# Hybrid SSD and gated-linear-attention block with a Strassen-multiplied feed-forward layer

A Trainium2 kernel in Tile, and a series of changes to it. Each change is traced through the code, then its result is given.

The kernel carries 512 tokens of width 1024 through a norm, an SSD branch in four groups, a gated linear attention branch in four heads, a gated merge, a feed-forward layer and a final norm. Weights come by DMA into `raw` tiles; `S` copies a rounded high part, `V` or `G` subtracts it to get the low part, and `TE` sums three products into PSUM tiles of the tags `mm` and `sm`, four slots each. The feed-forward down projection runs `strassen`, a generator of seven block products partly interleaved with the up projection, on operands that `combine` leaves in `ch` and `cl`. Waits between engines and DMA queues follow from the tiles that each instruction reads and writes, in code order; `ahead` shifts only the scheduling priority. A tile holds one of its tag's `bufs` slots from its first write until its last access, read or write, is done.

## The inputs

The reference program's inputs, by name, type and shape:

~~~text
x: float32 [1, 512, 1024]
p: float32 [1, 1, 512, 256]
mixer_norm: float32 [1, 1024]
w_in: float32 [1, 1024, 10288]
w_gla_gate: float32 [1, 16, 512]
b_gla_gate: float32 [1, 512]
gla_norm: float32 [1, 256]
w_ssm_conv: float32 [1, 4, 3072]
b_ssm_conv: float32 [1, 3072]
dt_bias: float32 [1, 32]
a_log: float32 [1, 32]
d_skip: float32 [1, 32]
ssm_norm: float32 [1, 2048]
w_branch_a: float32 [1, 1024, 1024]
w_branch_b: float32 [1, 2048, 1024]
w_out: float32 [1, 1024, 1024]
ffn_norm: float32 [1, 1024]
w_ffn_up: float32 [1, 1024, 5632]
w_ffn_conv: float32 [1, 3, 2816]
b_ffn_conv: float32 [1, 2816]
w_ffn_down: float32 [1, 2816, 1024]
ple_norm: float32 [1, 1024]
w_ple_gate: float32 [1, 1024, 1024]
w_ple_proj: float32 [1, 256, 1024]
final_norm: float32 [1024]
~~~

## The kernel

This version passes the check below. Parts that the changes do not touch are left out, as marked.

~~~python
from contextlib import ExitStack
import concourse.bass as bass
import concourse.tile as tile
from concourse import mybir
from concourse.masks import make_identity
from concourse._compat import with_exitstack
F32 = mybir.dt.float32
R = mybir.dt.float32r
AF = mybir.ActivationFunctionType
ALU = mybir.AluOpType
PSUM = bass.MemoryType.PSUM
P = 128
T = 512
NT = 4
D = 1024
KD = 8
EPS = 1e-6
GH = 4
GDV = 256
SG = 4
HPG = 8
FH = 2816
KF = FH // P
OFF_Q, OFF_K, OFF_V, OFF_G, OFF_ALR = 0, 512, 1024, 2048, 3072
OFF_Z = 3088
OFF_X = OFF_Z + 2048
OFF_DT = OFF_X + 3072
OFF_GA = OFF_DT + 32
OFF_GB = OFF_GA + 1024
TCARGS = dict(schedule_with_timeline_sim=True)
def f32(ap):
    return ap.bitcast(F32)
# ... lines 33 to 54 left out
):
    nc = tc.nc
    V, S, G, TE = nc.vector, nc.scalar, nc.gpsimd, nc.tensor
    cp = ctx.enter_context(tc.tile_pool(name="cp", bufs=1))
    wp = ctx.enter_context(tc.tile_pool(name="wp", bufs=1))
    hp = ctx.enter_context(tc.tile_pool(name="hp", bufs=1))
    rx = ctx.enter_context(ExitStack())
    rp = [rx.enter_context(tc.tile_pool(name="rp", bufs=1)), 2]
    pmm = ctx.enter_context(tc.tile_pool(name="pmm", bufs=1, space=PSUM))
    psm = ctx.enter_context(tc.tile_pool(name="psm", bufs=1, space=PSUM))
    def mm_ps(name):
        return pmm.tile([P, T], F32, tag="mm", name=name, bufs=4)
    def sm_ps(name):
        return psm.tile([P, T], F32, tag="sm", name=name, bufs=4)
    ident = cp.tile([P, P], F32, name="ident")
    make_identity(nc, ident)
    neghalf = cp.tile([P, 4], F32, name="neghalf")
    G.memset(neghalf, -0.5)
    cmask = cp.tile([P, P], F32, name="cmask")
    G.memset(cmask, 1.0)
    G.affine_select(
        out=cmask, in_=cmask, pattern=[[1, P]], compare_op=ALU.is_ge, fill=0.0,
        base=0, channel_multiplier=-1,
    )
    gmask = cp.tile([P, P], F32, name="gmask")
    G.memset(gmask, 1.0)
    G.affine_select(
        out=gmask, in_=gmask, pattern=[[1, P]], compare_op=ALU.is_ge, fill=0.0,
        base=0, channel_multiplier=-1,
    )
    G.memset(gmask[:64, 64:], 0.0)
    sel64 = cp.tile([64, 32], R, name="sel64")
    V.tensor_copy(sel64[0:32, :], ident[0:32, 0:32])
    V.tensor_copy(sel64[32:64, :], ident[32:64, 32:64])
    prm = cp.tile([P, 232], F32, name="prm")
    dsk = cp.tile([P, 32], F32, name="dsk")
    def load_params():
        nc.sync.dma_start(prm, params)
        nc.sync.dma_start(dsk, d_skip.to_broadcast([P, 32]))
    cw = prm[:, 0:96].rearrange("p (n k) -> p n k", k=4)
    cb = prm[:, 96:120]
# ... lines 96 to 102 left out
    def gain_bc(pool, name, src):
        t = pool.tile([P, D], F32, tag="gain", name=name, bufs=1)
        nc.sync.dma_start(t, src.to_broadcast([P, D]))
        return t
    nuid = [0]
    def uid():
        nuid[0] += 1
        return nuid[0]
    class ahead:
        def __init__(self, by=100000):
            self.by = by
        def __enter__(self):
            self.p = tc.cur_priority
            tc.cur_priority = self.p - self.by
        def __exit__(self, *a):
            tc.cur_priority = self.p
    def wload(parts, kt, ncols):
        raw = rp[0].tile([P, kt, ncols], F32, tag="raw", name=f"raw{uid()}", bufs=rp[1])
        c = 0
        for src in parts:
            n = src.shape[1]
            nc.sync.dma_start(
                raw[:, :, c : c + n], src.rearrange("(k p) n -> p k n", p=P)
            )
            c += n
        return raw
    def wsplit(raw, a, b, bufs=4, eng=V):
        u = uid()
        hi = wp.tile([P, a, b], R, tag="whi", name=f"whi{u}", bufs=bufs)
        lo = wp.tile([P, a, b], R, tag="wlo", name=f"wlo{u}", bufs=bufs)
        S.copy(hi, raw)
        eng.tensor_tensor(lo, raw, f32(hi), op=ALU.subtract)
        return hi, lo
    def mm3(ps, lh, ll, rh, rl, first, last):
        TE.matmul(ps, lhsT=lh, rhs=rh, start=first, stop=False)
        TE.matmul(ps, lhsT=lh, rhs=rl, start=False, stop=False)
        TE.matmul(ps, lhsT=ll, rhs=rh, start=False, stop=last)
    def proj_a(srcs, act, nk, emit, halves=False, raws=None):
        ah, al = act
        i = 0
# ... lines 143 to 163 left out
        while i < len(srcs):
# ... lines 165 to 185 left out
            i += n
    def proj_b(src, act, nk, emit, tail=False, split_last=False):
        pss = [mm_ps(f"pb{uid()}") for _ in range(NT)]
        ws = []
# ... lines 190 to 229 left out
    STEPS = (
# ... lines 231 to 238 left out
    def combine(pool, g2, ch, cl, j):
        t = pool.tile([P, 4, 256], F32, tag="cmb", name=f"cmb{uid()}", bufs=1)
        a1, a21, a22 = g2[:, :, :256], g2[:, 0, 256:], g2[:, 1, 256:]
        V.tensor_tensor(t[:, 0, :], a22, a21, op=ALU.subtract)
        V.tensor_tensor(t[:, 3, :], t[:, 0, :], a1[:, 0, :], op=ALU.add)
        V.tensor_tensor(t[:, 1, :], a1[:, 0, :], a21, op=ALU.subtract)
        V.tensor_tensor(t[:, 2, :], t[:, 3, :], a1[:, 1, :], op=ALU.subtract)
        for c, src in ((slice(0, 2), a1), (2, a22), (3, t[:, 0, :]), (slice(5, 7), t[:, 1:3, :])):
            S.copy(ch[:, c, j, :], src)
            V.tensor_tensor(cl[:, c, j, :], src, f32(ch[:, c, j, :]), op=ALU.subtract)
        S.activation(ch[:, 4, j, :], t[:, 3, :], AF.Copy, scale=-1.0)
        V.scalar_tensor_tensor(
            out=cl[:, 4, j, :], in0=t[:, 3, :], scalar=-1.0, in1=f32(ch[:, 4, j, :]),
            op0=ALU.mult, op1=ALU.subtract,
        )
    def weights(r, v, parts, kh):
        n = len(parts)
        if n < 3:
            raw = r[parts] = rp[0].tile([P, kh, 512], F32, tag="raw", name=f"raw{uid()}", bufs=rp[1])
            for i, q in enumerate(parts):
                blk = v[int(q[0]) - 1][:, :, 512 * int(q[1]) - 512 : 512 * int(q[1])]
                if i == 0:
                    nc.sync.dma_start(raw, blk)
                else:
                    nc.gpsimd.dma_start(raw, blk, accum_op=ALU.add)
            return raw
        raw, more = (r["11", "12"], "22") if n == 3 else (r["11", "12"], "21")
        if (more,) not in r:
            weights(r, v, (more,), kh)
        for k in range(0, kh, 2):
            q = slice(k, min(k + 2, kh))
            G.tensor_tensor(raw[:, q, :], raw[:, q, :], r[more,][:, q, :], op=ALU.add)
        return raw
    def strassen(src, ch, cl, kh, add):
        v = src.rearrange("(k two p) n -> two p k n", two=2, p=P)
        banks, r = {}, {}
        for n, (c, parts, b, th, h, sign) in enumerate(STEPS):
            with ahead():
                raw = r[parts] if parts in r else weights(r, v, parts, kh)
                ws = [wsplit(raw[:, k : min(k + 2, kh), :], min(2, kh - k), 512) for k in range(0, kh, 2)]
            new = b not in banks
            if new:
                banks[b] = [sm_ps(f"s{b}{uid()}") for _ in range(2)]
            for t in range(2):
                ps = banks[b][t]
                tok = slice(t * P, (t + 1) * P)
                for k in range(kh):
                    hi, lo = ws[k // 2]
                    a_h, a_l = ch[:, c, k, tok], cl[:, c, k, tok]
                    TE.matmul(ps, lhsT=a_h, rhs=hi[:, k % 2, :], start=new and k == 0, stop=False, skip_group_check=True)
                    TE.matmul(ps, lhsT=a_h, rhs=lo[:, k % 2, :], start=False, stop=False, skip_group_check=True)
                    TE.matmul(ps, lhsT=a_l, rhs=hi[:, k % 2, :], start=False, stop=k == kh - 1, skip_group_check=True)
                with ahead(50000):
                    add(2 * th + t, h, ps, sign, n)
            yield
    def rsqrt_mean(dst, ssq, inv, n):
        G.tensor_scalar(out=dst, in0=ssq, scalar1=inv, scalar2=EPS, op0=ALU.mult, op1=ALU.add)
        G.tensor_tensor(dst, dst, neghalf[:, :n], op=ALU.pow)
    class Norm:
        def __init__(self, pool, xt, name, tag="xn", bufs=2):
            self.x = [xt[:, :512], xt[:, 512:]]
            self.name = name
            xn = pool.tile([P, 2, 512], F32, tag=tag, name=name, bufs=bufs)
            self.xn = [xn[:, h, :] for h in range(2)]
            self.ss = cp.tile([P, 4], F32, tag="ss", name=name + "s", bufs=4)
            self.rs = cp.tile([P, 1], F32, tag="rs", name=name + "r", bufs=4)
            self.n = 0
        def square(self, h, a=0, b=512, eng=None):
            if eng is V:
                V.scalar_tensor_tensor(
                    out=self.xn[h][:, a:b], in0=self.x[h][:, a:b], scalar=1.0 / D, in1=self.x[h][:, a:b],
                    op0=ALU.mult, op1=ALU.mult, accum_out=self.ss[:, self.n : self.n + 1],
                )
            else:
                S.activation(self.xn[h][:, a:b], self.x[h][:, a:b], AF.Square, scale=D**-0.5, accum_out=self.ss[:, self.n : self.n + 1])
            self.n += 1
        def gather(self):
            n = self.n - 1
            V.tensor_scalar(
                out=self.ss[:, n : n + 1], in0=self.ss[:, n : n + 1],
                scalar1=EPS if n == 0 else self.ss[:, n - 1 : n], scalar2=None, op0=ALU.add,
            )
        def rstd(self):
            self.gather()
            G.tensor_tensor(self.rs, self.ss[:, self.n - 1 : self.n], neghalf[:, :1], op=ALU.pow)
        def scaled(self, gain, h):
            V.scalar_tensor_tensor(
                out=self.xn[h], in0=self.x[h], scalar=self.rs, in1=gain[:, 512 * h : 512 * h + 512],
                op0=ALU.mult, op1=ALU.mult,
            )
            return self.xn[h]
        def gained(self, gain, h):
            G.tensor_tensor(self.xn[h], self.x[h], gain[:, 512 * h : 512 * h + 512], op=ALU.mult)
        def scaled_gained(self, h, eng):
            if eng is V:
                V.tensor_scalar(out=self.xn[h], in0=self.xn[h], scalar1=self.rs, scalar2=None, op0=ALU.mult)
            else:
                S.activation(self.xn[h], self.xn[h], AF.Copy, scale=self.rs)
            return self.xn[h]
    def transpose_split(xn, dst, t, h, name):
        dh, dl = dst
        tok = slice(t * P, (t + 1) * P)
        ps = sm_ps(f"{name}{h}")
        for k in range(4):
            TE.transpose(ps[:, k * P : (k + 1) * P], xn[:, k * P : (k + 1) * P], ident)
        pv = ps.rearrange("p (k t) -> p k t", k=4)
        S.copy(dh[:, 4 * h : 4 * h + 4, tok], pv)
        V.tensor_tensor(
            dl[:, 4 * h : 4 * h + 4, tok], pv, f32(dh[:, 4 * h : 4 * h + 4, tok]), op=ALU.subtract
        )
    def norm_T(nm, gain, dst, t):
        nm.rstd()
        for h in range(2):
            transpose_split(nm.scaled(gain, h), dst, t, h, nm.name + "T")
    def new_hT(name):
        return (
            hp.tile([P, KD, T], R, tag="hTh", name=name + "h"),
            hp.tile([P, KD, T], R, tag="hTl", name=name + "l"),
        )
    hT = new_hT("h1")
    tiles0 = [16, 20, 0, 1]
    srcs0 = [w_in[:, OFF_X + ct * P : OFF_X + (ct + 1) * P] for ct in tiles0]
    with tc.tile_pool(name="xin", bufs=1, reuse_waits="tile") as xin:
        with ahead(200000):
            xts = [xin.tile([P, D], F32, name=f"xt{t}") for t in range(NT)]
            raw0 = [rp[0].tile([P, KD, 2 * P], F32, tag="raw", name=f"raw0_{i}", bufs=rp[1]) for i in range(2)]
            def load_x(t):
                nc.sync.dma_start(xts[t], x[t * P : (t + 1) * P, :])
            def load_w(i):
                nc.sync.dma_start(
                    raw0[i // 2][:, :, i % 2 * P : (i % 2 + 1) * P], srcs0[i].rearrange("(k p) n -> p k n", p=P)
                )
            load_x(0)
            g1 = gain_bc(xin, "g1", mixer_norm)
            load_x(1)
            load_w(0)
            load_x(2)
            load_w(1)
            load_x(3)
            load_w(2)
            load_w(3)
            nms = [Norm(xin, xts[t], f"xn{t}", bufs=4) for t in range(NT)]
            def sq(t):
                nms[t].square(0)
                nms[t].gather()
                nms[t].square(1, eng=V if t < 2 else None)
            def w0(i, eng=V):
                return wsplit(raw0[i // 2][:, :, i % 2 * P : (i % 2 + 1) * P], KD, P, eng=eng)
            sq(0)
            sq(1)
            norm_T(nms[0], g1, hT, 0)
            ws0 = [w0(0, G)]
            norm_T(nms[1], g1, hT, 1)
            for t in (2, 3):
                sq(t)
                ws0.append(w0(t - 1))
                for h in range(2):
                    nms[t].gained(g1, h)
                nms[t].rstd()
                for h in range(2):
                    transpose_split(nms[t].scaled_gained(h, V), hT, t, h, nms[t].name + "T")
            ws0.append(w0(3))
    load_params()
    mx = ctx.enter_context(ExitStack())
    ap_ = mx.enter_context(tc.tile_pool(name="accp", bufs=1, reuse_waits="tile"))
    accb = ap_.tile([P, KD, T], F32, name="accb")
    dx = ExitStack()
    dts = dx.enter_context(tc.tile_pool(name="dts", bufs=1, side="right"))
    alr = dts.tile([48, T], F32, name="alr")
    wgt = dts.tile([48, 512], F32, name="wgt")
    nc.sync.dma_start(wgt[32:48, :], w_gla_gate)
    qt = dts.tile([P, NT, P], F32, name="qt")
    ncsT = dts.tile([P, T], R, name="ncsT")
    cdb = dts.tile([P, NT, 32], F32, name="cdb")
    sx = ExitStack()
    sp = sx.enter_context(tc.tile_pool(name="sp", bufs=1, reuse_waits="tile"))
    sel = sp.tile([P, 2, HPG, P], R, name="sel")
    if True:
        pick = sp.tile([P, 2, P], F32, tag="S", name="pick", bufs=2)
        G.memset(pick, 0.0)
        for v in range(2):
            G.affine_select(
                out=pick[:, v, :], in_=pick[:, v, :], pattern=[[1, P]], compare_op=ALU.not_equal, fill=1.0,
                base=64 - 64 * v, channel_multiplier=-1,
            )
        G.memset(pick[64:65, 0, :64], 0.0)
        G.memset(pick[64:65, 0, 64:], 1.0)
        G.memset(pick[64:65, 1, :], 0.0)
        G.tensor_copy(sel[64:], pick[64:].unsqueeze(2).to_broadcast([64, 2, HPG, P]))
    def heads(ap, c0, g):
        return qt[:, c0, ap + 8 * g : ap + 8 * g + 8].unsqueeze(2).to_broadcast([P, 8, 64])
    def h8(ap):
        return ap.rearrange("p (j d) -> p j d", j=8)
    st = {}
    def ssd_tiles(g):
        Xg = sp.tile([P, NT, 512], F32, tag="Xg", name=f"Xg{g}", bufs=2)
        BT = sp.tile([P, T], F32, tag="BT", name=f"BT{g}", bufs=2)
        CT = sp.tile([P, T], F32, tag="CT", name=f"CT{g}", bufs=2)
        st.setdefault(g, {}).update(X=Xg, BT=BT, CT=CT)
    def ssd_proj(g, lo, hi, halves=False, raws=None):
        Xg, BT, CT = st[g]["X"], st[g]["BT"], st[g]["CT"]
        tiles = [16 + g, 20 + g] + [4 * g + i for i in range(4)]
        def emit(i, ps):
            i += lo
            ct = tiles[i]
            acc = sp.tile([P, T], F32, tag="acc", name=f"acc{ct}", bufs=2)
            S.activation(acc, ps, AF.Identity, scale=cw[:, ct, 3:4], bias=cb[:, ct : ct + 1])
            for s in (1, 2, 3):
                V.scalar_tensor_tensor(
                    out=acc[:, s:], in0=ps[:, : T - s], scalar=cw[:, ct, 3 - s : 4 - s], in1=acc[:, s:],
                    op0=ALU.mult, op1=ALU.add,
                )
            if i == 0:
# ... lines 452 to 454 left out
            else:
                S.activation(acc, acc, AF.Silu)
                pt = sm_ps(f"xt_{ct}")
                for c in range(NT):
                    TE.transpose(pt[:, c * P : (c + 1) * P], acc[:, c * P : (c + 1) * P], ident)
                S.copy(Xg[:, :, (i - 2) * P : (i - 1) * P], pt.rearrange("p (c d) -> p c d", c=NT))
        proj_a(
            [w_in[:, OFF_X + ct * P : OFF_X + (ct + 1) * P] for ct in tiles[lo:hi]], hT, KD, emit, halves, raws,
        )
    def ssd_z(g):
        sz = [sp.tile([P, 512], F32, tag="sz", name=f"sz{g}_{t}", bufs=4) for t in range(NT)]
        st.setdefault(g, {})["sz"] = sz
        proj_b(
            w_in[:, OFF_Z + 512 * g : OFF_Z + 512 * (g + 1)], hT, KD,
            lambda t, ps: S.activation(sz[t], ps, AF.Silu),
        )
    def ssd_pre(g):
        Xg, BT, CT = st[g]["X"], st[g]["BT"], st[g]["CT"]
        ps = sm_ps(f"bt{g}")
        for c in range(NT):
            TE.transpose(ps[:, c * P : (c + 1) * P], BT[:, c * P : (c + 1) * P], ident)
        Bt = sp.tile([P, NT, P], F32, tag="Bt", name=f"Btok{g}", bufs=1)
        S.copy(Bt, ps.rearrange("p (c n) -> p c n", c=NT))
        ps = sm_ps(f"sc{g}")
        for c in range(NT):
            cc = slice(c * P, (c + 1) * P)
            TE.matmul(ps[:, cc], lhsT=BT[:, cc], rhs=CT[:, cc], start=True, stop=True)
        sc = sp.tile([P, NT, P], F32, tag="sc", name=f"scm{g}", bufs=1)
        V.tensor_tensor(
            sc, ps.rearrange("p (c l) -> p c l", c=NT), cmask.unsqueeze(1).to_broadcast([P, NT, P]), op=ALU.mult
        )
        G.tensor_copy(
            sel[:64], sel64[:, 8 * g : 8 * g + 8].unsqueeze(1).unsqueeze(3).to_broadcast([64, 2, HPG, P])
        )
        Ls = [sp.tile([P, HPG, P], F32, tag="L", name=f"L{g}_{c}", bufs=4) for c in range(NT)]
        for j in range(HPG):
            h = 8 * g + j
            pb = sm_ps(f"bc{h}").rearrange("p (c v l) -> p c v l", c=NT, v=2)
            nv = ncsT.rearrange("p (c v l) -> p c v l", c=NT, v=2)
            for v in range(2):
                TE.matmul(pb[:, :, v, :], lhsT=sel[:, v, j, :], rhs=nv[:, :, v, :], start=True, stop=True)
            for c in range(NT):
                S.activation(
                    Ls[c][:, j, :].rearrange("p (v l) -> p v l", v=2), pb[:, c], AF.Exp, scale=-1.0,
                    bias=qt[:, c, 32 + h : 33 + h],
                )
        st[g].update(Bt=Bt, Ls=Ls, sc=sc)
    def ssd_core(g):
        Xg, CT, Bt, Ls, sc = (st[g][k] for k in ("X", "CT", "Bt", "Ls", "sc"))
        state = None
        if True:
            for c in range(NT):
                L = Ls[c]
                cc = slice(c * P, (c + 1) * P)
                V.tensor_tensor(L, L, sc[:, c : c + 1, :].to_broadcast([P, HPG, P]), op=ALU.mult)
                xdt = sp.tile([P, 512], F32, tag="xdt", name=f"xdt{g}_{c}", bufs=2)
                V.tensor_tensor(h8(xdt), h8(Xg[:, c, :]), heads(0, c, g), op=ALU.mult)
                po = None
                if c > 0:
                    po = sm_ps(f"yo{g}_{c}")
                    TE.matmul(po, lhsT=CT[:, cc], rhs=state, start=True, stop=True)
                py = sm_ps(f"yd{g}_{c}")
                for j in range(HPG):
                    TE.matmul(
                        py[:, j * 64 : (j + 1) * 64], lhsT=L[:, j, :], rhs=xdt[:, j * 64 : (j + 1) * 64],
                        start=True, stop=True,
                    )
                if c < NT - 1:
                    xdc = sp.tile([P, 512], F32, tag="xdc", name=f"xdc{g}_{c}", bufs=2)
                    G.tensor_tensor(h8(xdc), h8(Xg[:, c, :]), heads(96, c, g), op=ALU.mult)
                    pst = sm_ps(f"st{g}_{c}")
                    TE.matmul(pst, lhsT=Bt[:, c, :], rhs=xdc, start=True, stop=True)
                    ns = sp.tile([P, 512], F32, tag="S", name=f"S{g}_{c}", bufs=2)
                    if c == 0:
                        S.copy(ns, pst)
                    else:
                        G.tensor_tensor(
                            h8(ns), h8(state),
                            cdb[:, c, 8 * g : 8 * g + 8].unsqueeze(2).to_broadcast([P, 8, 64]), op=ALU.mult,
                        )
                        V.tensor_tensor(ns, ns, pst, op=ALU.add)
                G.tensor_tensor(
                    h8(Xg[:, c, :]), h8(Xg[:, c, :]),
                    dsk[:, 8 * g : 8 * g + 8].unsqueeze(2).to_broadcast([P, 8, 64]), op=ALU.mult,
                )
                V.tensor_tensor(Xg[:, c, :], Xg[:, c, :], py, op=ALU.add)
                if c > 0:
                    yt = sp.tile([P, 512], F32, tag="yt", name=f"yt{g}_{c}", bufs=2)
                    V.tensor_tensor(h8(yt), h8(po), heads(64, c, g), op=ALU.mult)
                    V.tensor_tensor(Xg[:, c, :], Xg[:, c, :], yt, op=ALU.add)
                if c < NT - 1:
                    state = ns
    def ssd_gate(g):
        Xg, sz = st[g]["X"], st[g]["sz"]
        ss = cp.tile([P, 4], F32, tag="ss4", name=f"yss{g}", bufs=2)
        rs = cp.tile([P, 4], F32, tag="rs4", name=f"yrs{g}", bufs=2)
# ... lines 551 to 556 left out
        obh = sp.tile([P, 4, T], R, tag="obh", name=f"obh{g}", bufs=1)
        obl = sp.tile([P, 4, T], R, tag="obl", name=f"obl{g}", bufs=1)
# ... lines 559 to 568 left out
    def ssd_branch(g):
        def emit(n, ps):
            if g == 0:
                S.copy(accb[:, n, :], ps)
            else:
                V.tensor_tensor(accb[:, n, :], accb[:, n, :], ps, op=ALU.add)
        proj_a(
            [w_branch_b[512 * g : 512 * (g + 1), n * P : (n + 1) * P] for n in range(KD)],
            st[g]["ob"], 4, emit,
        )
    ssd_tiles(0)
    ssd_proj(0, 0, 4, True, ws0)
    if True:
        raw = wload([w_in[:, OFF_DT : OFF_DT + 32], w_in[:, OFF_ALR : OFF_ALR + 16]], KD, 48)
        dhi, dlo = wsplit(raw, KD, 48)
        ps = mm_ps("psdt")
        for k in range(KD):
            mm3(ps[:48, :], dhi[:, k, :], dlo[:, k, :], hT[0][:, k, :], hT[1][:, k, :], k == 0, k == KD - 1)
        S.copy(alr[32:48, :], ps[32:48, :])
        go = ahead(60000)
        go.__enter__()
        def tl(tag, name, rows=32):
            return sp.tile([rows, T], F32, tag=tag, name=name, bufs=2)
        xr, ab = tl("xdt", "dt_x"), tl("xdt", "dt_ab")
        s1, s2 = tl("xdc", "dt_s1"), tl("xdc", "dt_s2")
        qq, Q = tl("yt", "dt_q"), tl("yt", "dt_Q", P)
        smask = tl("S", "smask")
        G.memset(smask, 1.0)
        G.memset(smask.rearrange("p (c l) -> p c l", c=NT)[:, :, 0:1], 0.0)
        far = sp.tile([P, 64], F32, tag="S", name="far", bufs=2)
        G.memset(far, 2.0**100)
        G.affine_select(
            out=far, in_=far, pattern=[[-1, 64]], compare_op=ALU.is_ge, fill=0.0, base=-65, channel_multiplier=1,
        )
        G.memset(far[64:65, :], 2.0**100)
        G.tensor_copy(
            ncsT[64:, :].rearrange("p (c l) -> p c l", l=64), far[64:, :].unsqueeze(1).to_broadcast([64, 8, 64])
        )
        ae = cp.tile([32, 1], F32, name="ae")
        S.activation(ae, alog, AF.Exp)
        V.tensor_scalar(out=xr, in0=ps[:32, :], scalar1=dtb, scalar2=None, op0=ALU.add)
        V.scalar_tensor_tensor(out=ab, in0=xr, scalar=-1.0, in1=xr, op0=ALU.mult, op1=ALU.max)
        S.activation(ab, ab, AF.Exp, scale=-1.0)
        V.tensor_scalar(out=s1, in0=ab, scalar1=2.0, scalar2=None, op0=ALU.add)
        V.reciprocal(s1, s1)
        V.tensor_tensor(s1, ab, s1, op=ALU.mult)
        V.tensor_tensor(s2, s1, s1, op=ALU.mult)
        V.tensor_scalar(out=qq, in0=s2, scalar1=1.0 / 15.0, scalar2=None, op0=ALU.mult)
        for k in range(6, 0, -1):
            V.scalar_tensor_tensor(
                out=qq, in0=qq, scalar=1.0 / (2 * k + 1), in1=s2, op0=ALU.add, op1=ALU.mult
            )
        V.scalar_tensor_tensor(out=qq, in0=qq, scalar=1.0, in1=s1, op0=ALU.add, op1=ALU.mult)
        V.tensor_scalar(out=xr, in0=xr, scalar1=0.0, scalar2=None, op0=ALU.max)
        V.scalar_tensor_tensor(out=xr, in0=qq, scalar=2.0, in1=xr, op0=ALU.mult, op1=ALU.add)
        S.copy(Q[0:32, :], xr)
        V.tensor_scalar(out=s1, in0=xr, scalar1=ae, scalar2=None, op0=ALU.mult)
        V.tensor_tensor_scan(out=s2, data0=smask, data1=s1, initial=0.0, op0=ALU.mult, op1=ALU.add)
        S.copy(Q[32:64, :], s2)
        S.copy(ncsT[0:32, :], s2)
        V.tensor_tensor(ab, s2, f32(ncsT[0:32, :]), op=ALU.subtract)
        S.copy(ncsT[32:64, :], ab)
        S.activation(Q[64:96, :], s2, AF.Exp, scale=-1.0)
        s2v = s2.rearrange("p (c l) -> p c l", c=NT)
        V.tensor_tensor(
            s1.rearrange("p (c l) -> p c l", c=NT), s2v, s2v[:, :, P - 1 : P].to_broadcast([32, NT, P]),
            op=ALU.subtract,
        )
        S.activation(s1, s1, AF.Exp)
        V.tensor_tensor(qq, s1, xr, op=ALU.mult)
        S.copy(Q[96:128, :], qq)
        ps = sm_ps("psq")
        for c in range(NT):
            TE.transpose(ps[:, c * P : (c + 1) * P], Q[:, c * P : (c + 1) * P], ident)
        V.tensor_copy(qt, ps.rearrange("p (c q) -> p c q", c=NT))
        ps = sm_ps("pscd")
        TE.matmul(
            ps[:, : NT * 32], lhsT=ident[:, P - 1 : P].to_broadcast([P, P]), rhs=qt[:, :, 64:96],
            start=True, stop=True,
        )
        V.tensor_copy(cdb, ps[:, : NT * 32].rearrange("p (c h) -> p c h", c=NT))
# ... lines 650 to 670 left out
    oap = gx.enter_context(tc.tile_pool(name="oap", bufs=1, reuse_waits="tile"))
    oah = oap.tile([P, KD, T], R, name="oah")
    oal = oap.tile([P, KD, T], R, name="oal")
    bcp = gx.enter_context(tc.tile_pool(name="bcp", bufs=1, reuse_waits="tile"))
    ggx = ExitStack()
    gp = ggx.enter_context(tc.tile_pool(name="gp", bufs=1, reuse_waits="tile"))
    gsm = gp.tile([P, T], F32, name="gsm")
    G.memset(gsm, 1.0)
    G.memset(gsm.rearrange("p (c l) -> p c l", c=8)[:, :, 0:1], 0.0)
    bcum = [bcp.tile([P, T], F32, tag="bc", name=f"bcum{h}", bufs=4) for h in range(GH)]
    v0 = gp.tile([P, NT, 512], F32, tag="v", name="v0", bufs=2)
    gtmp = []
    for h in range(GH):
# ... lines 684 to 686 left out
        e = gp.tile([P, T], F32, tag=f"E{1 + h // 2}", name=f"ge{h}", bufs=2)
# ... lines 688 to 698 left out
    def c64(ap):
        return ap.rearrange("p (c l) -> p c l", c=8)
    def ev(ap, o):
        return ap.rearrange("p (c two l) -> p c two l", c=4, two=2)[:, :, o, :]
    def gla_pair_proj(hp2):
        qk = [None] * 4
        ex = []
        for hh in range(2):
            h = 2 * hp2 + hh
            bc = bcum[h]
            E1 = gp.tile([P, T], F32, tag="E1", name=f"E1_{h}", bufs=2)
            E2 = gp.tile([P, T], F32, tag="E2", name=f"E2_{h}", bufs=2)
            E3 = gp.tile([P, T], F32, tag="E3", name=f"E3_{h}", bufs=2)
# ... lines 712 to 716 left out
        def emit(i, ps):
            hh = i % 2
            h = 2 * hp2 + hh
            E1, E2, E3 = ex[hh]
            if i < 2:
                V.scalar_tensor_tensor(
                    out=E1, in0=ps, scalar=float(P) ** -0.5, in1=E1, op0=ALU.mult, op1=ALU.mult
                )
            else:
                V.tensor_tensor(E2, ps, E2, op=ALU.mult)
                V.tensor_tensor(E3, ps, E3, op=ALU.mult)
        dec = []
        for hh in range(2):
            h = 2 * hp2 + hh
            dc = gp.tile([P, 8], F32, tag="dc", name=f"dc{h}", bufs=2)
            V.tensor_copy(dc, c64(ex[hh][0])[:, :, 63])
            d2 = gp.tile([P, 4], F32, tag="d2", name=f"d2{h}", bufs=2)
# ... lines 734 to 736 left out
        v = v0 if hp2 == 0 else gp.tile([P, NT, 512], F32, tag="v", name=f"v{hp2}", bufs=2)
        sg = gp.tile([P, NT, 512], F32, tag="sg", name=f"sg{hp2}", bufs=1)
# ... lines 739 to 752 left out
    def gla_core(h, ex, dec, v, sg):
# ... lines 754 to 766 left out
        att = gp.tile([P, 4, P], F32, tag="att", name=f"attT{h}", bufs=1)
# ... lines 768 to 771 left out
        qi = gp.tile([P, T], F32, tag="qi", name=f"qi{h}", bufs=1)
        S.copy(ev(qi, 0), ev(qtl, 0))
        V.tensor_tensor(ev(qi, 1), ev(qtl, 1), dv[:, :, 0:1].to_broadcast([P, 4, 64]), op=ALU.mult)
        ks = gp.tile([P, T], F32, tag="ks", name=f"ks{h}", bufs=1)
# ... lines 776 to 781 left out
        kt_ = gp.tile([P, 4, P], F32, tag="kst", name=f"kstok{h}", bufs=1)
        S.copy(kt_, ps.rearrange("p (c d) -> p c d", c=4))
        on = gp.tile([P, 4, 256], F32, tag="on", name=f"on{h}", bufs=1)
        state = None
        for p2 in range(2):
            po = sm_ps(f"o{h}_{p2}")
            ss = cp.tile([P, 2], F32, tag="ss2", name=f"oss{h}_{p2}", bufs=2)
            rs = cp.tile([P, 2], F32, tag="rs2", name=f"ors{h}_{p2}", bufs=2)
            for pi in range(2):
# ... lines 791 to 795 left out
                if pp < 3:
                    pu = sm_ps(f"u{h}_{pp}")
                    TE.matmul(pu[:, :256], lhsT=kt_[:, pp, :], rhs=v[:, pp, vc], start=True, stop=True)
                    ns = gp.tile([P, 256], F32, tag="gS", name=f"gS{h}_{pp}", bufs=2)
# ... lines 800 to 833 left out
    mtp = gx.enter_context(tc.tile_pool(name="mtp", bufs=1, reuse_waits="tile"))
    mth = mtp.tile([P, KD, T], R, name="mth")
    mtl = mtp.tile([P, KD, T], R, name="mtl")
    gates = {}
    def gate_pair(n0):
        def emit(i, ps):
            n, ab = n0 + i % 2, i // 2
            pool, tag = (mtp, "sg") if n0 % 4 else (bcp, "bc")
            s = pool.tile([P, T], F32, tag=tag, name=f"sgt{ab}_{n}", bufs=4)
            S.activation(s, ps, AF.Sigmoid)
            if ab == 1:
                G.tensor_tensor(s, s, accb[:, n, :], op=ALU.mult)
            gates[ab, n] = s
# ... lines 847 to 850 left out
    def branch_pair(n0):
        def emit(i, ps):
            n = n0 + i
            s = gates[0, n]
            V.tensor_tensor(s, s, ps, op=ALU.mult)
            V.tensor_tensor(s, s, gates[1, n], op=ALU.add)
            S.copy(mth[:, n, :], s)
            V.tensor_tensor(mtl[:, n, :], s, f32(mth[:, n, :]), op=ALU.subtract)
        proj_a([w_branch_a[:, (n0 + i) * P : (n0 + i + 1) * P] for i in range(2)], (oah, oal), KD, emit)
# ... lines 860 to 867 left out
    x2p = ctx.enter_context(tc.tile_pool(name="x2p", bufs=1, side="right", reuse_waits="tile"))
    x2 = [x2p.tile([P, D], F32, name=f"x2_{t}") for t in range(NT)]
    for t in range(NT):
        nc.scalar.dma_start(x2[t], x[t * P : (t + 1) * P, :])
    lnp = ctx.enter_context(tc.tile_pool(name="lnp", bufs=1, side="right", reuse_waits="tile"))
    xnp = gx.enter_context(tc.tile_pool(name="xnp", bufs=1, side="right", reuse_waits="tile"))
    g2 = gain_bc(lnp, "g2", ffn_norm)
    h2 = new_hT("h2")
    def residual(nm, h, after=None):
        cols = slice(h * 512, (h + 1) * 512)
        def emit(t, ps):
            V.tensor_tensor(x2[t][:, cols], x2[t][:, cols], ps, op=ALU.add)
            if h == 1:
                n = Norm(xnp, x2[t], f"{nm}{t}")
                n.square(0)
                n.gather()
                n.square(1)
                after(n, t)
        return emit
# ... lines 887 to 895 left out
    rp[:] = fx.enter_context(tc.tile_pool(name="rp2", bufs=1, reuse_waits="tile")), 5
    fax = ExitStack()
    cmp = fax.enter_context(tc.tile_pool(name="cmp", bufs=1, reuse_waits="tile"))
    ch = cmp.tile([P, 7, 4, 256], R, name="ch")
    cl = cmp.tile([P, 7, 4, 256], R, name="cl")
    acts, done = {}, [0]
    def comb(j):
        combine(cmp, acts[2 * j], ch, cl, j % 4)
    def up_emit_for(n0):
        def emit(i, ps):
            n = n0 + i % 2
            if i == 0:
                acts[n0] = cmp.tile([P, 2, T], F32, tag="g2", name=f"g2_{n0}", bufs=5)
# ... lines 909 to 922 left out
    def up(j):
        n0 = 2 * j
        proj_a(
            [w_ffn_up[:, o + (n0 + i) * P : o + (n0 + i + 1) * P] for o in (0, FH) for i in range(2)],
            h2, KD, up_emit_for(n0), n0 == 0,
        )
    nms = {}
    def down(q):
        kh = min(4, KF // 2 - 4 * q)
        last = 4 * q + kh == KF // 2
        def add(t, h, ps, sign, n):
            xs = x2[t][:, h * 512 : (h + 1) * 512]
            V.tensor_tensor(xs, xs, ps, op=ALU.add if sign > 0 else ALU.subtract)
            if not last:
                return
            if n in (3, 5):
                nms[t] = Norm(cmp, x2[t], f"x3n{t}", "g2", 5)
                nms[t].square(1)
                nms[t].gather()
            elif n in (4, 6):
                nms[t].square(0)
                norm_T(nms[t], g3, h3, t)
        return strassen(w_ffn_down[1024 * q : 1024 * q + 256 * kh, :], ch, cl, kh, add)
    def run(d, n):
        for _ in range(n):
            next(d)
    def over(q):
        done[0] = q + 1
        with ahead(50000):
            for j in sorted(acts):
                if j // 8 == q + 1:
                    comb(j // 2)
# ... lines 955 to 962 left out
    up(7)
    g3 = gain_bc(lnp, "g3", ple_norm)
    d = down(1)
    for j, n in ((8, 4), (9, 3)):
        up(j)
        run(d, n)
    over(1)
    pt = rp[0].tile([P, NT, 256], F32, tag="raw", name="pt", bufs=rp[1])
    nc.sync.dma_start(pt, p.rearrange("(t q) d -> q t d", q=P))
    pTh, pTl = (cmp.tile([P, 2, T], R, tag="g2", name=f"pT{c}", bufs=5) for c in "hl")
    for k in range(2):
        ps = sm_ps(f"pT{k}")
        for t in range(NT):
            TE.transpose(ps[:, t * P : (t + 1) * P], pt[:, t, k * P : (k + 1) * P], ident)
        S.copy(pTh[:, k, :], ps)
        V.tensor_tensor(pTl[:, k, :], ps, f32(pTh[:, k, :]), op=ALU.subtract)
    up(10)
    h3 = new_hT("h3")
    held = []
    proj_b(w_ple_proj[:, :512], (pTh, pTl), 2, lambda t, ps: held.append(ps))
    run(down(2), 7)
    pjs = [rp[0].tile([P, 4, 512], F32, tag="raw", name=f"pj{i}", bufs=rp[1]) for i in range(2)]
    pj = [[pjs[t // 2][:, 2 * (t % 2) + h, :] for h in range(2)] for t in range(NT)]
    for t in range(NT):
        S.copy(pj[t][0], held[t])
    proj_b(w_ple_proj[:, 512:], (pTh, pTl), 2, lambda t, ps: S.copy(pj[t][1], ps))
    fax.close()
    gtp = fx.enter_context(tc.tile_pool(name="gtp", bufs=1, reuse_waits="tile"))
    def piece(name, dt=F32):
        return gtp.tile([P, T], dt, tag="g", name=name, bufs=24)
    g4 = gain_bc(lnp, "g4", final_norm)
    fin = [None] * NT
    def add_gated(t, h, a, b, ps):
        s = piece(f"psig{h}_{t}_{a}")[:, a:b]
# ... lines 997 to 1052 left out
def kernel(**inputs):
# ... lines 1054 to 1058 left out
    for name, a in _layout(inputs).items():
        arrays[f"in_{name}_dram"] = a
        args.append(
            nc.dram_tensor(f"in_{name}_dram", a.shape, mybir.dt.from_np(a.dtype), kind="ExternalInput").ap()
        )
    args.append(nc.dram_tensor("out_0_dram", (T, D), F32, kind="ExternalOutput").ap())
# ... lines 1065 to 1069 left out
~~~

## The check

Each version is built for the chip and then run in the instruction-level simulator with its race detector on. The run must end, and the outputs must be finite and agree with the reference within bounds. A version can fail by a data race (a PSUM bank conflict among them), a semaphore race, a deadlock, NaN or inf, wrong values, a read of memory that it has not written, or a refusal by the build. The simulator fills memory that was never written with NaN and refuses most reads of bytes that still belong to an earlier tile. Tile gives a tile its slot at its first write; tiles of one tag take their slots in the order in which the code first writes them, while other ready work may be reordered; a deadlock over slots is found when the kernel is built.

## Change 1, to the kernel above

~~~diff
--- before.py
+++ after.py
@@ -306,11 +306,11 @@
         def square(self, h, a=0, b=512, eng=None):
             if eng is V:
                 V.scalar_tensor_tensor(
-                    out=self.xn[h][:, a:b], in0=self.x[h][:, a:b], scalar=1.0 / D, in1=self.x[h][:, a:b],
+                    out=self.xn[h][:, a:b], in0=self.x[h][:, a:b], scalar=1.0, in1=self.x[h][:, a:b],
                     op0=ALU.mult, op1=ALU.mult, accum_out=self.ss[:, self.n : self.n + 1],
                 )
             else:
-                S.activation(self.xn[h][:, a:b], self.x[h][:, a:b], AF.Square, scale=D**-0.5, accum_out=self.ss[:, self.n : self.n + 1])
+                S.activation(self.xn[h][:, a:b], self.x[h][:, a:b], AF.Square, accum_out=self.ss[:, self.n : self.n + 1])
             self.n += 1
         def gather(self):
             n = self.n - 1
~~~

The change drops the 1/D factor from both branches of `Norm.square`, the scalar `1.0 / D` on `V` and `scale=D**-0.5` on `S`, and leaves `gather` and `rstd` as they are. Two things are to be checked: whether the two branches leave partial sums of one scale in `self.ss`, and whether the value that `rstd` raises to the power -0.5 is the mean square plus `EPS`.

The `V` branch forms `in0` times 1.0 times `in1` and sums it through `accum_out`. The `S` branch is `AF.Square` with neither scale nor bias, and the Trainium skill's page "ScalarE: Activation LUTs" gives an ACTIVATE as the function of scale times input plus bias. Each branch leaves the plain sum of the squares of its piece in its column of `self.ss`, so the partial sums share one scale.

`gather` adds `EPS` to column 0, and at its second call it adds column 0 to column 1. `rstd` then raises the last column, column 1 after two calls of `square`, to `neghalf`, which holds -0.5. The base of that power is the sum of 1024 squares plus `EPS`. For a mean square m this gives (1024 m + 1e-6) to the power -0.5, which is about 1/32 of the wanted value, since `D` is 1024.

`scaled` and `scaled_gained` multiply by `self.rs`, and `transpose_split` copies the product into `hT`. The projections of `hT` pass through `Silu` and the softplus of the `dt` block, which do not cancel a factor of 1/32. The output values are wrong.

Verdict: it gives wrong values.

Result: the version gave wrong values.

~~~text
output 0 (1, 512, 1024): relative error 9.983e-01 (under 2e-2 is asked for); farthest at (0, 46, 332): -0.08194141834974289 for -13.319181442260742
~~~

## Change 2, to the kernel above

~~~diff
--- before.py
+++ after.py
@@ -251,30 +251,18 @@
             out=cl[:, 4, j, :], in0=t[:, 3, :], scalar=-1.0, in1=f32(ch[:, 4, j, :]),
             op0=ALU.mult, op1=ALU.subtract,
         )
-    def weights(r, v, parts, kh):
-        n = len(parts)
-        if n < 3:
-            raw = r[parts] = rp[0].tile([P, kh, 512], F32, tag="raw", name=f"raw{uid()}", bufs=rp[1])
-            for i, q in enumerate(parts):
-                blk = v[int(q[0]) - 1][:, :, 512 * int(q[1]) - 512 : 512 * int(q[1])]
-                if i == 0:
-                    nc.sync.dma_start(raw, blk)
-                else:
-                    nc.gpsimd.dma_start(raw, blk, accum_op=ALU.add)
-            return raw
-        raw, more = (r["11", "12"], "22") if n == 3 else (r["11", "12"], "21")
-        if (more,) not in r:
-            weights(r, v, (more,), kh)
-        for k in range(0, kh, 2):
-            q = slice(k, min(k + 2, kh))
-            G.tensor_tensor(raw[:, q, :], raw[:, q, :], r[more,][:, q, :], op=ALU.add)
-        return raw
     def strassen(src, ch, cl, kh, add):
         v = src.rearrange("(k two p) n -> two p k n", two=2, p=P)
-        banks, r = {}, {}
+        banks = {}
         for n, (c, parts, b, th, h, sign) in enumerate(STEPS):
             with ahead():
-                raw = r[parts] if parts in r else weights(r, v, parts, kh)
+                raw = rp[0].tile([P, kh, 512], F32, tag="raw", name=f"raw{uid()}", bufs=rp[1])
+                for i, q in enumerate(parts):
+                    blk = v[int(q[0]) - 1][:, :, 512 * int(q[1]) - 512 : 512 * int(q[1])]
+                    if i == 0:
+                        nc.sync.dma_start(raw, blk)
+                    else:
+                        nc.gpsimd.dma_start(raw, blk, accum_op=ALU.add)
                 ws = [wsplit(raw[:, k : min(k + 2, kh), :], min(2, kh - k), 512) for k in range(0, kh, 2)]
             new = b not in banks
             if new:
@@ -408,23 +396,11 @@
     wgt = dts.tile([48, 512], F32, name="wgt")
     nc.sync.dma_start(wgt[32:48, :], w_gla_gate)
     qt = dts.tile([P, NT, P], F32, name="qt")
-    ncsT = dts.tile([P, T], R, name="ncsT")
+    dram = ctx.enter_context(tc.tile_pool(name="dram", bufs=1, space=bass.MemoryType.DRAM))
+    ncsd = dram.tile([NT, 32, P], F32, name="ncsd")
     cdb = dts.tile([P, NT, 32], F32, name="cdb")
     sx = ExitStack()
     sp = sx.enter_context(tc.tile_pool(name="sp", bufs=1, reuse_waits="tile"))
-    sel = sp.tile([P, 2, HPG, P], R, name="sel")
-    if True:
-        pick = sp.tile([P, 2, P], F32, tag="S", name="pick", bufs=2)
-        G.memset(pick, 0.0)
-        for v in range(2):
-            G.affine_select(
-                out=pick[:, v, :], in_=pick[:, v, :], pattern=[[1, P]], compare_op=ALU.not_equal, fill=1.0,
-                base=64 - 64 * v, channel_multiplier=-1,
-            )
-        G.memset(pick[64:65, 0, :64], 0.0)
-        G.memset(pick[64:65, 0, 64:], 1.0)
-        G.memset(pick[64:65, 1, :], 0.0)
-        G.tensor_copy(sel[64:], pick[64:].unsqueeze(2).to_broadcast([64, 2, HPG, P]))
     def heads(ap, c0, g):
         return qt[:, c0, ap + 8 * g : ap + 8 * g + 8].unsqueeze(2).to_broadcast([P, 8, 64])
     def h8(ap):
@@ -483,20 +459,16 @@
         V.tensor_tensor(
             sc, ps.rearrange("p (c l) -> p c l", c=NT), cmask.unsqueeze(1).to_broadcast([P, NT, P]), op=ALU.mult
         )
-        G.tensor_copy(
-            sel[:64], sel64[:, 8 * g : 8 * g + 8].unsqueeze(1).unsqueeze(3).to_broadcast([64, 2, HPG, P])
-        )
         Ls = [sp.tile([P, HPG, P], F32, tag="L", name=f"L{g}_{c}", bufs=4) for c in range(NT)]
-        for j in range(HPG):
-            h = 8 * g + j
-            pb = sm_ps(f"bc{h}").rearrange("p (c v l) -> p c v l", c=NT, v=2)
-            nv = ncsT.rearrange("p (c v l) -> p c v l", c=NT, v=2)
-            for v in range(2):
-                TE.matmul(pb[:, :, v, :], lhsT=sel[:, v, j, :], rhs=nv[:, :, v, :], start=True, stop=True)
-            for c in range(NT):
+        for c in range(NT):
+            src = ncsd[c : c + 1, 8 * g : 8 * g + 8, :].rearrange("c h l -> c (h l)").to_broadcast([P, HPG * P])
+            nc.sync.dma_start(Ls[c].rearrange("p h l -> p (h l)"), src)
+            own = qt[:, c, 32 + 8 * g : 40 + 8 * g].unsqueeze(2).to_broadcast([P, HPG, P])
+            V.tensor_tensor(Ls[c], Ls[c], own, op=ALU.max)
+            for j in range(HPG):
+                h = 8 * g + j
                 S.activation(
-                    Ls[c][:, j, :].rearrange("p (v l) -> p v l", v=2), pb[:, c], AF.Exp, scale=-1.0,
-                    bias=qt[:, c, 32 + h : 33 + h],
+                    Ls[c][:, j, :], Ls[c][:, j, :], AF.Exp, scale=-1.0, bias=qt[:, c, 32 + h : 33 + h],
                 )
         st[g].update(Bt=Bt, Ls=Ls, sc=sc)
     def ssd_core(g):
@@ -595,15 +567,6 @@
         smask = tl("S", "smask")
         G.memset(smask, 1.0)
         G.memset(smask.rearrange("p (c l) -> p c l", c=NT)[:, :, 0:1], 0.0)
-        far = sp.tile([P, 64], F32, tag="S", name="far", bufs=2)
-        G.memset(far, 2.0**100)
-        G.affine_select(
-            out=far, in_=far, pattern=[[-1, 64]], compare_op=ALU.is_ge, fill=0.0, base=-65, channel_multiplier=1,
-        )
-        G.memset(far[64:65, :], 2.0**100)
-        G.tensor_copy(
-            ncsT[64:, :].rearrange("p (c l) -> p c l", l=64), far[64:, :].unsqueeze(1).to_broadcast([64, 8, 64])
-        )
         ae = cp.tile([32, 1], F32, name="ae")
         S.activation(ae, alog, AF.Exp)
         V.tensor_scalar(out=xr, in0=ps[:32, :], scalar1=dtb, scalar2=None, op0=ALU.add)
@@ -625,9 +588,8 @@
         V.tensor_scalar(out=s1, in0=xr, scalar1=ae, scalar2=None, op0=ALU.mult)
         V.tensor_tensor_scan(out=s2, data0=smask, data1=s1, initial=0.0, op0=ALU.mult, op1=ALU.add)
         S.copy(Q[32:64, :], s2)
-        S.copy(ncsT[0:32, :], s2)
-        V.tensor_tensor(ab, s2, f32(ncsT[0:32, :]), op=ALU.subtract)
-        S.copy(ncsT[32:64, :], ab)
+        for c in range(NT):
+            nc.scalar.dma_start(ncsd[c], s2[:, c * P : (c + 1) * P])
         S.activation(Q[64:96, :], s2, AF.Exp, scale=-1.0)
         s2v = s2.rearrange("p (c l) -> p c l", c=NT)
         V.tensor_tensor(
~~~

The change replaces the `sel`/`ncsT` matmuls with a broadcast read of `ncsd` from DRAM and a max against `own`, and loads `raw` afresh in every `strassen` step. Two things are to be checked: whether each read into `Ls[c]` follows the `ncsd` writes it needs, and whether the max keeps `Exp` finite while leaving the entries that `cmask` keeps unaltered.

`ncsd` is a tile of a DRAM pool, so its accesses are tracked like those of any tile. Four `nc.scalar.dma_start(ncsd[c], ...)` store `s2` after the scan. `ssd_pre` also needs `qt`, filled further down, and its read of `ncsd[c : c + 1, ...]`, 8 x 128 values for the 1024 columns of `Ls[c]`, waits for the completed store.

Columns 32 to 63 of `qt` are `Q[32:64, :]`, which is `s2`, so `own` is `s2` at row m. The `Exp` argument is `s2`[m] minus max(`s2`[l], `s2`[m]), never above 0. `s1` is a softplus times `ae`, hence not negative, and `smask` resets the scan only where a chunk begins. For l >= m, which `cmask` keeps, the max is `s2`[l] itself. Other entries become 1 and meet a 0 in `sc`.

In `strassen` the copy, the accumulating DMAs and `wsplit` share one `raw`. The Trainium skill's page "DMA: Bandwidth & Descriptors" asks an accumulate to wait for the earlier DMA's semaphore; the shared tile brings that wait. Each `raw` returns its slot, one of five, after `wsplit`.

Verdict: it passes the check.

Result: the version passed the check.

## Change 3, on top of change 2

~~~diff
--- before.py
+++ after.py
@@ -83,9 +83,6 @@
         base=0, channel_multiplier=-1,
     )
     G.memset(gmask[:64, 64:], 0.0)
-    sel64 = cp.tile([64, 32], R, name="sel64")
-    V.tensor_copy(sel64[0:32, :], ident[0:32, 0:32])
-    V.tensor_copy(sel64[32:64, :], ident[32:64, 32:64])
     prm = cp.tile([P, 232], F32, name="prm")
     dsk = cp.tile([P, 32], F32, name="dsk")
     def load_params():
@@ -251,18 +248,30 @@
             out=cl[:, 4, j, :], in0=t[:, 3, :], scalar=-1.0, in1=f32(ch[:, 4, j, :]),
             op0=ALU.mult, op1=ALU.subtract,
         )
+    def weights(r, v, parts, kh):
+        n = len(parts)
+        if n < 3:
+            raw = r[parts] = rp[0].tile([P, kh, 512], F32, tag="raw", name=f"raw{uid()}", bufs=rp[1])
+            for i, q in enumerate(parts):
+                blk = v[int(q[0]) - 1][:, :, 512 * int(q[1]) - 512 : 512 * int(q[1])]
+                if i == 0:
+                    nc.sync.dma_start(raw, blk)
+                else:
+                    nc.gpsimd.dma_start(raw, blk, accum_op=ALU.add)
+            return raw
+        raw, more = (r["11", "12"], "22") if n == 3 else (r["11", "12"], "21")
+        if (more,) not in r:
+            weights(r, v, (more,), kh)
+        for k in range(0, kh, 2):
+            q = slice(k, min(k + 2, kh))
+            G.tensor_tensor(raw[:, q, :], raw[:, q, :], r[more,][:, q, :], op=ALU.add)
+        return raw
     def strassen(src, ch, cl, kh, add):
         v = src.rearrange("(k two p) n -> two p k n", two=2, p=P)
-        banks = {}
+        banks, r = {}, {}
         for n, (c, parts, b, th, h, sign) in enumerate(STEPS):
             with ahead():
-                raw = rp[0].tile([P, kh, 512], F32, tag="raw", name=f"raw{uid()}", bufs=rp[1])
-                for i, q in enumerate(parts):
-                    blk = v[int(q[0]) - 1][:, :, 512 * int(q[1]) - 512 : 512 * int(q[1])]
-                    if i == 0:
-                        nc.sync.dma_start(raw, blk)
-                    else:
-                        nc.gpsimd.dma_start(raw, blk, accum_op=ALU.add)
+                raw = r[parts] if parts in r else weights(r, v, parts, kh)
                 ws = [wsplit(raw[:, k : min(k + 2, kh), :], min(2, kh - k), 512) for k in range(0, kh, 2)]
             new = b not in banks
             if new:
~~~

The change removes `sel64` and restores `weights`, which keeps loaded blocks in `r` and forms the three- and four-part sums in place on `G`. Two things are to be checked: whether no remaining instruction uses `sel64`, and whether each in-place add to `r["11", "12"]` comes after the `wsplit` reads of its earlier value, with every reused `raw` still holding its slot.

`sel64` had its reader in the `G.tensor_copy` into `sel[:64]` in `ssd_pre`. The version it starts from has neither that copy nor `sel`; its `ssd_pre` reads `ncsd` and `qt`. The three removed lines fed nothing.

`weights` adds into `r["11", "12"]` on `G`, two planes of `k` at a time. That lookup needs the two-part step to have come first, with its `wsplit` calls, an `S.copy` and a subtraction per pair of planes. The add is traced after them and touches the same bytes, so it waits for those reads, and the `wsplit` that follows waits for the add. The matmuls of the earlier step read `whi` and `wlo` tiles, which keep the earlier value.

`raw` has five slots here. `weights` reaches across steps for three keys only: `r["11", "12"]`, the block "22" and the block "21". While these hold three slots, two remain for the other `raw` tiles of `strassen` and `up`, each of which is free after its own `wsplit`. A held block waits for later steps whose loads find a slot, so no circle closes over `raw`; the kernel above, which passes, has the same `weights`, the same `strassen` and the same five slots.

Verdict: it passes the check.

Result: the version passed the check.

## Change 4, to the kernel above

~~~diff
--- before.py
+++ after.py
@@ -963,13 +963,16 @@
     up(7)
     g3 = gain_bc(lnp, "g3", ple_norm)
     d = down(1)
-    for j, n in ((8, 4), (9, 3)):
+    for j, n in ((8, 3), (9, 3), (10, 1)):
         up(j)
         run(d, n)
     over(1)
-    pt = rp[0].tile([P, NT, 256], F32, tag="raw", name="pt", bufs=rp[1])
+    h3 = new_hT("h3")
+    def quad(name, dt=F32):
+        return cmp.tile([P, 2, T], dt, tag="g2", name=name, bufs=5)
+    pt = quad("pt").rearrange("p a (t d) -> p (a t) d", t=2)
     nc.sync.dma_start(pt, p.rearrange("(t q) d -> q t d", q=P))
-    pTh, pTl = (cmp.tile([P, 2, T], R, tag="g2", name=f"pT{c}", bufs=5) for c in "hl")
+    pTh, pTl = quad("pTh", R), quad("pTl", R)
     for k in range(2):
         ps = sm_ps(f"pT{k}")
         for t in range(NT):
~~~

The change adds a `j = 10` pass to the loop over `down(1)`, calls `new_hT("h3")` after `over(1)`, and takes `pt` from tag `g2`; the later `up(10)` and `new_hT("h3")` lines stay. Two things are to be checked: whether five `g2` slots serve the `acts` tiles, `pt`, `pTh` and `pTl` in first-write order, and whether both `up(10)` calls leave `ch` and `cl` right for `down(2)`.

`up(8)`, `up(9)` and `up(10)` write `acts` tiles 16, 18 and 20, three of the five `g2` slots. `over(1)` combines the keys with `j // 8 == 2`, these three, and so releases them. `pt` and `pTh` can take the other two; `pTl` waits for a combine traced before it, which waits for `up` and `down(1)`, traced earlier still. `pt` is free after its eight transposes, which leaves room for the second `g2_20`. `pTh` and `pTl` stay until the last `proj_b`, leaving three slots for `x3n`. Step 4 uses the `nms[t]` that step 3 made, so two such tiles are live per token half.

The `run` counts are 3 + 3 + 1 = 7, so all of `down(1)` is traced before `over(1)` rewrites `ch` and `cl`. `down(2)` has `kh` = min(4, 11 - 8) = 3 and reads planes 0, 1 and 2, the values of `j % 4` for 8, 9 and 10. Both `up(10)` calls multiply the same columns by the same `h2`, so plane 2 holds equal values. The first `h3` pair is never written and takes no slot from `h2`.

Verdict: it passes the check.

Result: the version passed the check.

## Change 5, on top of change 3

~~~diff
--- before.py
+++ after.py
@@ -472,8 +472,6 @@
         for c in range(NT):
             src = ncsd[c : c + 1, 8 * g : 8 * g + 8, :].rearrange("c h l -> c (h l)").to_broadcast([P, HPG * P])
             nc.sync.dma_start(Ls[c].rearrange("p h l -> p (h l)"), src)
-            own = qt[:, c, 32 + 8 * g : 40 + 8 * g].unsqueeze(2).to_broadcast([P, HPG, P])
-            V.tensor_tensor(Ls[c], Ls[c], own, op=ALU.max)
             for j in range(HPG):
                 h = 8 * g + j
                 S.activation(
@@ -487,7 +485,10 @@
             for c in range(NT):
                 L = Ls[c]
                 cc = slice(c * P, (c + 1) * P)
-                V.tensor_tensor(L, L, sc[:, c : c + 1, :].to_broadcast([P, HPG, P]), op=ALU.mult)
+                V.scalar_tensor_tensor(
+                    out=L, in0=L, scalar=1.0, in1=sc[:, c : c + 1, :].to_broadcast([P, HPG, P]),
+                    op0=ALU.min, op1=ALU.mult,
+                )
                 xdt = sp.tile([P, 512], F32, tag="xdt", name=f"xdt{g}_{c}", bufs=2)
                 V.tensor_tensor(h8(xdt), h8(Xg[:, c, :]), heads(0, c, g), op=ALU.mult)
                 po = None
~~~

The change removes the max against `own` before the `Exp` in `ssd_pre` and has `ssd_core` take the minimum of `L` and 1.0 as it multiplies by `sc`. Two things are to be checked: whether `Exp` on the unclamped `Ls[c]` writes only values that the minimum turns into finite ones, and whether the minimum leaves the entries that `cmask` keeps at their right values.

`Ls[c]` receives `s2`[l] in every row m, and `S.activation` writes exp(`s2`[m] - `s2`[l]) back into it. `s2` is a running sum of `xr` times `ae` that restarts only with each chunk of 128. For l < m the argument is the decay collected between l and m, which is positive, and nothing in `ssd_pre` caps it now. fp32 exp overflows above 88.7, an average step of 0.70 over 127 steps. Softplus alone gives 0.69 at 0, and `ae` = exp(`alog`) multiplies it. In a head that decays faster than this, the far entries below l = m become +inf as `Exp` writes them; in code order this begins with `Ls[0]` of group 0 if that group has such a head.

The minimum with 1.0 stands in `ssd_core`, after that write. For l >= m the argument is not positive, so the exponential is at most 1 and the minimum leaves it alone; the kept entries are right. For the others it yields 1, which meets a 0 in `sc`.

In the printed code the inf would go no further than that minimum. The check refuses the inf where `Exp` leaves it.

Verdict: it produces NaN or inf.

Result: the version produced NaN or inf.

~~~text
NonfiniteError: dt.float32@L0_0_579_set+256:[[1024, 128], [1, 128]]_acted has 4808 nonfinite elements, 29.345703125%
~~~
